# A change to a kernel

A Trainium2 kernel in Tile. Each change is traced through the code before it is run; then its result is given, and at the end why.

## The inputs

From the reference program:

~~~python
D_MODEL = 1024
BATCH = 1
SEQ = 512
DEPTH = 2
DEC_BATCH = 8
DEC_SEQ = 4
PAST_LEN = 256
PAGE_SIZE = 128
MIX = D_MODEL
MIX_A = MIX // 2
H_A = 4
DA = MIX_A // (2 * H_A)
DV_A = 2 * DA
MIX_B = MIX - MIX_A
H_B = 4
DB = MIX_B // H_B
HI = 8
DI = 64
TOPK_MAX = 256
QBLOCK = 128
MIX_C = MIX // 2
MIX_D = MIX - MIX_C
POOL_WINDOWS = (2, 4, 8, 16)
N_POOL_GROUPS = len(POOL_WINDOWS)
C_GROUP = MIX_C // N_POOL_GROUPS
POOL_BUF = max(POOL_WINDOWS) - 1
CHUNK = 128
D_GROUPS = 4
D_GROUP_W = MIX_D // D_GROUPS
D_FF = 4 * D_MODEL
N_EVEN = (DEPTH + 1) // 2
N_ODD = DEPTH // 2
ALPHA = (2 * DEPTH) ** 0.25
BETA = (8 * DEPTH) ** -0.25
EPS = 1e-5
E_SIZES = (2 * H_A * DA, 2 * H_A * DA, H_A * DV_A, H_B * DB, DB, DB, HI * DI, DI, HI)
E_COLS = sum(E_SIZES)
O_COLS = MIX_C + 2 * MIX_D
kernel_name = 'hybrid_diffattn_dsa_pool_sgu_step'
~~~

The reference program's inputs, by name, type and shape:

~~~text
x_prompt: float32 [1, 512, 1024]
x_sample: float32 [8, 4, 1024]
cache_a: float32 [1, 20, 128, 4, 256]
cache_b: float32 [1, 20, 128, 320]
state_pool: float32 [1, 8, 15, 512]
page_table: int32 [8, 2]
w_in_e: float32 [1, 1024, 2888]
lam_e: float32 [1, 4, 64]
subln_g: float32 [1, 128]
w_out_e: float32 [1, 1024, 1024]
w_in_o: float32 [1, 1024, 1536]
w_pool: float32 [1, 4, 128, 128]
pool_scale: float32 [1, 512]
sgu_g: float32 [1, 512]
sgu_b: float32 [1, 512]
w_s: float32 [1, 4, 128, 128]
b_s: float32 [1, 4, 128]
w_out_o: float32 [1, 1024, 1024]
w_mlp1: float32 [2, 1024, 4096]
w_mlp2: float32 [2, 4096, 1024]
ln_g: float32 [2, 2, 1024]
ln_b: float32 [2, 2, 1024]
~~~

## The kernel

This version passes the check below. Parts that the changes do not touch are left out, as marked.

~~~python
import math
from contextlib import ExitStack
import numpy as np
import concourse.bass as bass
import concourse.tile as tile
from concourse import mybir
from concourse._compat import with_exitstack
F32 = mybir.dt.float32
F32R = mybir.dt.float32r
I32 = mybir.dt.int32
AF = mybir.ActivationFunctionType
OP = mybir.AluOpType
AX = mybir.AxisListType
PSUM = bass.MemoryType.PSUM
NEG = -1.0e30
SENT = -3.0e38
BIG = 3.0e38
# ... lines 18 to 24 stand in the diff
    return bass.AP(tensor=ap.tensor, offset=ap.offset, ap=[[0, 128], [1, n]])
@with_exitstack
def step(ctx: ExitStack, tc, I, O):
    nc = tc.nc
# ... lines 29 to 35 stand in the diff
        return p
    def ps_s():
        p = psum.tile([128, 512], F32, name="s", bufs=2)
        return p
    def ps_t():
        p = psum.tile([128, 512], F32, name="t", bufs=2)
        return p
# ... lines 43 to 79 stand in the diff
    ident = consts.tile([128, 128], F32)
# ... lines 81 to 94 stand in the diff
        p0 = c0.enter_context(tc.tile_pool(name="p0", bufs=1))
        NE = 12
# ... lines 97 to 109 stand in the diff
        pt_i = p0.tile([128, 16], I32)
        SP.dma_start(pt_i, bcast_rows(I["page_table"], 16))
        pt_f = p0.tile([128, 16], F32)
        V.tensor_copy(pt_f, pt_i)
        prow = p0.tile([128, 1], F32)
        G.iota(prow, pattern=[[0, 1]], base=0, channel_multiplier=1, allow_small_or_imprecise_dtypes=True)
        rows = p0.tile([128, 16], I32)
        V.tensor_scalar(rows, pt_f, 128.0, prow, op0=OP.mult, op1=OP.add)
        rows64 = p0.tile([64, 16], I32)
        V.tensor_scalar(rows64, pt_f[:64], 64.0, prow[:64], op0=OP.mult, op1=OP.add)
        def gather(out, src, i, r=rows):
# ... lines 121 to 128 stand in the diff
        ldot = p0.tile([128, 2], F32)
        for i in range(2):
            V.tensor_tensor_reduce(out=lscr, in0=lamr[:, 2 * i], in1=lamr[:, 2 * i + 1], scale=1.0, scalar=0.0,
                                   op0=OP.mult, op1=OP.add, accum_out=ldot[:, i:i + 1])
        A.activation(ldot, ldot, AF.Exp)
        nlam = p0.tile([128, 1], F32)
        V.tensor_sub(nlam, ldot[:, 1:2], ldot[:, 0:1])
        V.tensor_scalar(nlam, nlam, -LAM_INIT, None, op0=OP.add)
        g08 = p0.tile([128, 1], F32)
        SP.dma_start(g08, I["subln_g"])
        V.tensor_scalar(g08, g08, 1.0 - LAM_INIT, None, op0=OP.mult)
        S = p0.tile([128, 23, 32], F32)
        wsrc = I["w_in_e"]
        cnt = {"w": 0, "ev": 0}
        def copy_out(out, in_):
            cnt["ev"] += 1
            if cnt["ev"] % 2:
                A.activation(out, in_, AF.Copy)
            else:
                V.tensor_copy(out, in_)
        def eproj(slot, kiw=False):
            if kiw:
# ... lines 151 to 163 stand in the diff
                return e, e2
# ... lines 165 to 170 stand in the diff
        def index_scores(qi):
            L = 128 * (qi + 1)
            pt = ps_t()
            PE.transpose(pt[:, :128], KI[:, 128 * qi:128 * qi + 128], ident)
            V.tensor_scalar(wn[:, qi], pt[:, 64:72], float(np.float32(8 ** -0.5)) * 0.125, None, op0=OP.mult)
            wk = p0.tile([128, L], F32, name=f"wk{qi}")
            work[qi] = wk
            for h in range(8):
                r0 = 64 * (h % 2)
                kk = KI2 if h % 2 else KI
                s = ps_s()
# ... lines 182 to 198 left out
        G.affine_select(m32, m32, pattern=[[-4, 8], [-1, 4]], base=0, channel_multiplier=1,
                        compare_op=OP.is_ge, fill=NEG)
        G.affine_select(m32, m32, pattern=[[4, 8], [0, 4]], base=3, channel_multiplier=-1,
                        compare_op=OP.is_ge, fill=NEG)
# ... lines 203 to 206 left out
        smask = p0.tile([128, 288], F32)
        V.memset(smask[:, :256], 0.0)
        pt = ps_t()
# ... lines 210 to 212 left out
        def sample_index():
# ... lines 214 to 247 left out
            wks = p0.tile([32, 296], F32)
# ... lines 249 to 258 left out
        def soft(s, L, mask, scale, name, sums):
            sm = p0.tile([128, 512], F32, name=name, bufs=2)
            nb = p0.tile([128, 1], F32, name="nb", bufs=4)
            V.tensor_tensor_reduce(out=sm[:, :L], in0=s, in1=mask, scale=-scale, scalar=BIG,
                                   op0=OP.add, op1=OP.min, accum_out=nb)
            A.activation(sm[:, :L], sm[:, :L], AF.Exp, bias=nb, scale=-1.0, accum_out=sums)
            return sm
        def rms_rows(o, r1, n, w):
            on = p0.tile([128, n, 128], F32, name="on" + w)
            V.tensor_mul(on, o, r1[:, :, None].to_broadcast([128, n, 128]))
            sq = p0.tile([128, n, 128], F32, name="relu", bufs=2)
            A.activation(sq, on, AF.Square)
            ss = p0.tile([128, n], F32, name="ss" + w)
            V.tensor_reduce(ss, sq, axis=AX.X, op=OP.add)
            V.tensor_scalar(ss, ss, 1.0 / 128.0, EPS, op0=OP.mult, op1=OP.add)
            G.tensor_tensor(ss, ss, mhalf[:, :n], op=OP.pow)
# ... lines 275 to 281 stand in the diff
            hi, lo = oh[:, ktile, c0_:c1_], ol[:, ktile, c0_:c1_]
            if scale is not None:
                A.activation(hi, src, AF.Copy, scale=scale)
                V.scalar_tensor_tensor(lo, src, scale, hi.bitcast(F32), op0=OP.mult, op1=OP.subtract)
            else:
                A.activation(hi, src, AF.Copy)
                V.tensor_sub(lo, src, hi.bitcast(F32))
        def diff_head(h):
            q = eproj(SQ + h)
            k = eproj(SK + h)
            v = eproj(SV + h)
            SP.dma_start(O["a_p"][h, 0], k)
            SP.dma_start(O["a_p"][h, 1], v)
            return q, k, v
        def diff_attn(h, q, k, v):
# ... lines 297 to 301 left out
            sums = p0.tile([128, 2, 4], F32, name="sums", bufs=2)
            o = ps_o()
            for qi in range(4):
                L = 128 * (qi + 1)
# ... lines 306 to 318 left out
                at = p0.tile([128, 512], F32, name="at", bufs=2)
# ... lines 320 to 323 left out
            r1 = p0.tile([128, 4], F32, name="r1", bufs=2)
            V.reciprocal(r1, sums[:, 0])
            on = rms_rows(o.rearrange("p (a b) -> p a b", a=4), r1, 4, "")
# ... lines 327 to 331 left out
        def sparse_block(qi, QB, KB, vbn):
            L = 128 * (qi + 1)
            mask = tri[:, 384:] if qi == 0 else work[qi]
            o = ps_o()
            for h in range(4):
# ... lines 337 to 345 left out
                at = p0.tile([128, 512], F32, name="at", bufs=2)
                copy_out(at[:, :L], pt[:, :L])
                for j in range(qi + 1):
                    PE.matmul(o[:, 128 * h:128 * h + 128], vbn[:, j], at[:, 128 * j:128 * j + 128],
                              start=j == 0, stop=j == qi)
            oh, ol = OA[qi // 2]
            c0_ = 128 * (qi % 2)
            ov = o.rearrange("p (a b) -> p a b", a=4)
            hi, lo = oh[:, 4:8, c0_:c0_ + 128], ol[:, 4:8, c0_:c0_ + 128]
            A.activation(hi, ov, AF.Copy)
            V.tensor_sub(lo, ov, hi.bitcast(F32))
        QKV = {}
# ... lines 358 to 368 stand in the diff
        SP.dma_start(O["b_p"][1], VB)
        QB = [eproj(SQB + h) for h in range(4)]
        for qi in (1, 2, 3):
            topk(work[qi], 16)
        sample_select(wks)
        pt = ps_t()
        for j in range(4):
            PE.transpose(pt[:, 128 * j:128 * j + 128], VB[:, 128 * j:128 * j + 128], ident)
        vbn = p0.tile([128, 4, 128], F32, name="vbn")
# ... lines 378 to 389 stand in the diff
                PE.transpose(pt[:32, 128 * i:128 * i + 128], S[:, SV + j if j < 4 else SVB], ident)
            V.tensor_copy(vsn[:, a:a + n].rearrange("p a b -> p (a b)"), pt[:32, :128 * n])
        def att_t(e):
            pt = ps_t()
            for g in range(2):
                PE.transpose(pt[:, 128 * g:128 * g + 128], e[:, 128 * g:128 * g + 128], ident)
            PE.transpose(pt[:32, 256:384], e[:, 256:288], ident)
            at = p0.tile([128, 512], F32, name="at", bufs=2)
            A.activation(at[:, :256], pt[:, :256], AF.Copy)
# ... lines 399 to 475 stand in the diff
            for i in range(16):
                s, g = i // 2, i % 2
                PE.matmul(stv[:, g, :, 4 * s:4 * s + 4], kbp[:, s, g],
                          S[:, SQB:SQB + 4, 4 * s:4 * s + 4], start=True, stop=True)
            ssb = p0.tile([128, 2, 2, 128], F32, name="ssb")[:, 0]
            A.activation(ssb.rearrange("p a b -> p (a b)"), st_[:, :256], AF.Copy)
            s_ = ps_s()
            for g in range(2):
                PE.transpose(s_[:, 128 * g:128 * g + 128], ssb[:, g], ident)
            for h in range(4):
                PE.matmul(s_[32 * h:32 * h + 32, 256:288], S[:, SQB + h], S[:, SKB], start=True, stop=True)
# ... lines 487 to 490 left out
            at = att_t(e)
            vbp = p0.tile([128, 8, 2, 128], F32, name="pb")
            for i in range(16):
                gather(vbp[:, i // 2, i % 2], I["cache_vb"], i)
            o = ps_o()
            ov = o[:, :128].rearrange("p (h r) -> p h r", h=4)
            av = at[:, :256].rearrange("p (g h r) -> p g h r", g=2, h=4)
# ... lines 498 to 501 left out
            on_ = ps_t()
            PE.matmul(on_[:, :128], vsn[:, 4], at[:32, 256:384], start=True, stop=True)
            ot = p0.tile([128, 128], F32, name="ot")
# ... lines 505 to 600 stand in the diff
                        compare_op=OP.is_ge, fill=0.0)
        wpl = p2.tile([128, 4, 128], F32)
        SP.dma_start(wpl, I["w_pool"])
        psc = p2.tile([128, 4], F32)
        SP.dma_start(psc, I["pool_scale"])
        bsb = p2.tile([128, 4, 128], F32)
        SP.dma_start(bsb.rearrange("p a b -> p (a b)"), bcast_rows(I["b_s"], 512))
        sgg = p2.tile([128, 512], F32)
        SP.dma_start(sgg, bcast_rows(I["sgu_g"], 512))
        sgb = p2.tile([128, 512], F32)
        SP.dma_start(sgb, bcast_rows(I["sgu_b"], 512))
        wss = p2.tile([32, 4, 32], F32)
        G.memset(wss, 0.0)
        for s in range(8):
            SP.dma_start(wss[4 * s:4 * s + 4, :, 4 * s:4 * s + 4], I["w_s"][0:4, :, 0:4])
        G.affine_select(wss, wss, pattern=[[0, 4], [1, 32]], base=0, channel_multiplier=-1,
                        compare_op=OP.is_ge, fill=0.0)
        rcnt = p2.tile([128, 4, 16], F32)
        for g, w in enumerate(WIN):
            V.memset(rcnt[:, g], 1.0 / w)
            for t in range(w - 1):
                V.memset(rcnt[:, g, t:t + 1], 1.0 / (t + 1))
        xe = p2.tile([128, 4, 16 + 512], F32)
# ... lines 624 to 631 stand in the diff
            V.bn_stats(st6[:n], src)
            V.bn_aggr(mv[:n], st6[:n])
            rs = p2.tile([128, 1], F32, name="rs", bufs=2)
            V.tensor_scalar(rs[:n], mv[:n, 1:2], EPS, None, op0=OP.add)
            G.tensor_tensor(rs[:n], rs[:n], mhalf[:n, 0:1], op=OP.pow)
            V.tensor_scalar(out, src, mv[:n, 0:1], rs[:n], op0=OP.subtract, op1=OP.mult)
            G.tensor_mul(out, out, sgg[:n])
            G.tensor_add(out, out, sgb[:n])
# ... lines 640 to 649 stand in the diff
                pt = ps_t()
                for g in range(4):
                    PE.transpose(pt[:, 128 * g:128 * g + 128], vt[g][:, 128 * b:128 * b + 128], ident)
                vn = p2.tile([128, 512], F32, name="vnn", bufs=2)
                norm_rows(pt, vn, 128)
                p = ps_s()
                for g in range(4):
                    PE.matmul(p[:, 128 * g:128 * g + 128], vn[:, 128 * g:128 * g + 128], wsm[:, g],
                              start=True, stop=True)
# ... lines 659 to 677 stand in the diff
                    step_ *= 2
                V.scalar_tensor_tensor(pl[:, :256], src[:, off:off + 256], 1.0 / w, xe[:, g, base:base + 256],
                                       op0=OP.mult, op1=OP.subtract)
                if hf == 0:
# ... lines 682 to 760 stand in the diff
    parts = [qi]
    for h in (0, 1):
        parts += [q[h:h + 1], k[h:h + 1], v[h:h + 1]]
    parts += [kb, vb, qb]
    for h in (2, 3):
        parts += [q[h:h + 1], k[h:h + 1], v[h:h + 1]]
    d["w_in_e"] = c(np.concatenate(parts, 0))
    d["w_kiw"] = c(w[:, 2816:].reshape(8, 128, 72).transpose(1, 0, 2))
    d["w_out_e"] = c(_tiles(i["w_out_e"][0]))
    d["w_in_o"] = c(_tiles(i["w_in_o"][0]))
    d["w_out_o"] = c(_tiles(i["w_out_o"][0]))
# ... lines 772 to 794 left out
def kernel(**inputs):
    import concourse.bacc as bacc
    from concourse.bass_utils import run_bass_kernel_spmd
    d = _layout({k: np.asarray(v) for k, v in inputs.items()})
    nc = bacc.Bacc("TRN2", target_bir_lowering=False, num_devices=1)
    I = {n: nc.dram_tensor("in_" + n, a.shape, mybir.dt.from_np(a.dtype), kind="ExternalInput").ap()
         for n, a in d.items()}
    O = {n: nc.dram_tensor("out_" + n, s, F32, kind="ExternalOutput").ap() for n, s in _OUT.items()}
    with tile.TileContext(nc) as tc:
        step(tc, I, O)
# ... lines 805 to 813 stand in the diff
    a_s = np.stack([s[:, 0:4], s[:, 4:8]], 2).reshape(1, 8, 4, 4, 256)
    b_s = np.concatenate([s[:, 8], s[:, 9], s[:, 10, :64]], -1).reshape(1, 8, 4, 320)
    pool_p = r["pool_p"].transpose(2, 1, 0).reshape(1, 1, 15, 512)
    pool_s = r["pool_s"].transpose(2, 3, 1, 0).reshape(1, 8, 15, 512)
    v_s = r["v_s"].reshape(1, 8, 4, 512)
    return (y_p, y_s, c(a_p), c(b_p), c(pool_p), c(a_s), c(b_s), c(pool_s), c(v_s))
~~~

## The check

Each version is built for the chip and then run in the instruction-level simulator with its race detector on. The run must end, and the outputs must be finite and agree with the reference within bounds. A version can fail by a data race, a semaphore race, a deadlock, NaN or inf, wrong values, a read of memory that it has not written, or a refusal by the build. The simulator fills memory that was never written with NaN and refuses most reads of bytes that still belong to an earlier tile. Tile gives a tile its slot at its first write; tiles of one tag take their slots in the order in which the code first writes them, while other ready work may be reordered; a deadlock over slots is found when the kernel is built.

## Change 1, to the kernel above

~~~diff
--- before.py
+++ after.py
@@ -18,7 +18,7 @@
 ALPHA = 4.0 ** 0.25
 EPS = 1e-5
 LAM_INIT = 0.8 - 0.6 * math.exp(0.0)
-T = 272
+TH = (256, 288)
 WIN = (2, 4, 8, 16)
 SK, SV, SKB, SVB, SKI, SQ, SQB, SQI = 0, 4, 8, 9, 10, 11, 15, 19
 def bcast_rows(ap, n):
@@ -29,7 +29,7 @@
     V, A, G, PE, SP = nc.vector, nc.scalar, nc.gpsimd, nc.tensor, nc.sync
     consts = ctx.enter_context(tc.tile_pool(name="consts", bufs=1))
     acts = ctx.enter_context(tc.tile_pool(name="acts", bufs=2))
-    wp = ctx.enter_context(tc.tile_pool(name="wp", bufs=4))
+    wp = ctx.enter_context(tc.tile_pool(name="wp", bufs=1))
     psum = ctx.enter_context(tc.tile_pool(name="psum", bufs=1, space=PSUM))
     def pmm():
         p = psum.tile([128, 512], F32, name="mm", bufs=3)
@@ -43,37 +43,48 @@
     def ps_o():
         p = psum.tile([128, 512], F32, name="o", bufs=1)
         return p
-    state = {"n": 0, "wide": None}
-    def piece(src, cols=128):
+    NW = 3
+    state = {"n": 0, "wide": None, "lo": "G"}
+    later = []
+    def flush():
+        while later:
+            later.pop(0)()
+    def piece(src, cols=128, parts=1, dma=None):
         raw = wp.tile([128, 8, 128], F32, name="wraw", bufs=2)
         if cols < 128:
-            G.memset(raw[:, :, cols:], 0.0)
-        SP.dma_start(raw[:, :, :cols], src)
+            V.memset(raw[:, :, cols:], 0.0)
         n = state["n"]
         state["n"] += 1
-        pool, nb = wp, 4
+        pool, nb = wp, NW
         if state["wide"] is not None:
             more, m = state["wide"]
-            if n % (4 + m) >= 4:
+            if n % (NW + m) >= NW:
                 pool, nb = more, m
         hi = pool.tile([128, 8, 128], F32R, name="whi", bufs=nb)
         lo = pool.tile([128, 8, 128], F32R, name="wlo", bufs=nb)
-        A.activation(hi, raw, AF.Copy)
-        G.tensor_sub(lo, raw, hi.bitcast(F32))
+        e = {"G": G, "V": V}[state["lo"][n % len(state["lo"])]]
+        for i in range(parts):
+            k = slice(8 // parts * i, 8 // parts * (i + 1))
+            (dma or SP).dma_start(raw[:, k, :cols], src[:, k])
+            A.activation(hi[:, k], raw[:, k], AF.Copy)
+            e.tensor_sub(lo[:, k], raw[:, k], hi[:, k].bitcast(F32))
+        for _ in range(2):
+            if later:
+                later.pop(0)()
         return hi, lo
     def proj(w, x):
         wh, wl = w
         xh, xl = x
         p = pmm()
-        o = p[:, :T]
+        o = p[:, :xh.shape[2]]
         for k in range(8):
             PE.matmul(o, wh[:, k], xh[:, k], start=k == 0, stop=False)
             PE.matmul(o, wh[:, k], xl[:, k], start=False, stop=False)
             PE.matmul(o, wl[:, k], xh[:, k], start=False, stop=k == 7)
         return o
-    def act_pair(name):
-        h = acts.tile([128, 8, T], F32R, name=name + "h", bufs=2)
-        l = acts.tile([128, 8, T], F32R, name=name + "l", bufs=2)
+    def act_pair(name, hf):
+        h = acts.tile([128, 8, TH[hf]], F32R, name=f"{name}h{hf}", bufs=1)
+        l = acts.tile([128, 8, TH[hf]], F32R, name=f"{name}l{hf}", bufs=1)
         return h, l
     jp = consts.tile([128, 128], I32)
     G.iota(jp, pattern=[[1, 128]], base=0, channel_multiplier=-1)
@@ -81,14 +92,20 @@
     V.tensor_scalar(ident, jp, 0.0, None, op0=OP.is_equal)
     ones = consts.tile([128, 128], F32)
     V.memset(ones, 1.0 / 1024.0)
+    ones8 = consts.tile([128, 128], F32)
+    V.memset(ones8, 1.0 / 128.0)
     epsc = consts.tile([128, 1], F32)
     V.memset(epsc, EPS)
     mhalf = consts.tile([128, 4], F32)
     V.memset(mhalf, -0.5)
     lng = consts.tile([128, 2, 2, 8], F32)
-    SP.dma_start(lng, I["ln_g"])
     lnb = consts.tile([128, 2, 2, 8], F32)
-    SP.dma_start(lnb, I["ln_b"])
+    lnba = consts.tile([128, 2, 2, 8], F32)
+    def ln_consts():
+        SP.dma_start(lng, I["ln_g"])
+        SP.dma_start(lnb, I["ln_b"])
+        G.tensor_scalar(lnba, lnb, ALPHA, None, op0=OP.mult)
+    later.append(ln_consts)
     X = [None, None]
     OA = [None, None]
     with ExitStack() as c0:
@@ -97,13 +114,16 @@
         def etile():
             e = p0.tile([128, 512], F32, name="e", bufs=NE)
             return e
+        state["lo"] = "V"
+        W0 = piece(I["w_in_e"][0], parts=2, dma=A)
         for hf in range(2):
-            X[hf] = act_pair("xa")
-            for k in range(8):
-                raw = etile()[:, :T]
-                SP.dma_start(raw, I["x"][hf][:, k])
-                A.activation(X[hf][0][:, k], raw, AF.Copy)
-                V.tensor_sub(X[hf][1][:, k], raw, X[hf][0][:, k].bitcast(F32))
+            X[hf] = act_pair("xa", hf)
+            n = 1 if hf else 2
+            for k in range(0, 8, n):
+                raw = etile()[:, :n * TH[hf]].rearrange("p (a b) -> p a b", a=n)
+                (A if hf else SP).dma_start(raw, I[f"x{hf}"][:, k:k + n])
+                A.activation(X[hf][0][:, k:k + n], raw, AF.Copy)
+                V.tensor_sub(X[hf][1][:, k:k + n], raw, X[hf][0][:, k:k + n].bitcast(F32))
         tri = p0.tile([128, 512], F32)
         V.memset(tri[:, :384], 0.0)
         V.tensor_scalar(tri[:, 384:], jp, 0.0, NEG, op0=OP.is_gt, op1=OP.mult)
@@ -121,8 +141,10 @@
             G.indirect_dma_start(out=out, out_offset=None, in_=src,
                                  in_offset=bass.IndirectOffsetOnAxis(ap=r[:, i:i + 1], axis=0))
         kx = p0.tile([64, 8, 2, 128], F32, name="pb")
+        def g_kx(i):
+            later.append(lambda: gather(kx[:, i // 2, i % 2], I["cache_i"], i, rows64))
         for i in range(16):
-            gather(kx[:, i // 2, i % 2], I["cache_i"], i, rows64)
+            g_kx(i)
         lamr = p0.tile([128, 4, 64], F32)
         SP.dma_start(lamr.rearrange("p a b -> p (a b)"), bcast_rows(I["lam"], 256))
         lscr = p0.tile([128, 64], F32)
@@ -151,13 +173,14 @@
                 w = piece(I["w_kiw"], 72)
                 e2 = p0.tile([128, 512], F32, name="ki2")
             else:
-                w = piece(wsrc[cnt["w"]])
+                w = W0 if cnt["w"] == 0 else piece(wsrc[cnt["w"]])
                 cnt["w"] += 1
             e = etile()
             for hf in range(2):
                 p = proj(w, X[hf])
                 A.activation(e[:, 256 * hf:256 * hf + 256], p[:, :256], AF.Copy)
-                V.tensor_copy(S[:, slot, 16 * hf:16 * hf + 16], p[:, 256:])
+                if hf:
+                    V.tensor_copy(S[:, slot], p[:, 256:])
                 if kiw:
                     V.tensor_copy(e2[64:128, 256 * hf:256 * hf + 256], p[0:64, :256])
             if kiw:
@@ -165,6 +188,7 @@
             return e
         QI = [eproj(SQI + c) for c in range(4)]
         KI, KI2 = eproj(SKI, kiw=True)
+        state["lo"] = "G"
         SP.dma_start(O["b_p"][2, 0:64], KI[0:64])
         wn = p0.tile([128, 4, 8], F32)
         work = {}
@@ -275,7 +299,7 @@
             V.tensor_mul(on, on, ss[:, :, None].to_broadcast([128, n, 128]))
             return on
         for hf in range(2):
-            OA[hf] = act_pair("ha")
+            OA[hf] = act_pair("ha", hf)
         def split_to(hf, ktile, cols, src, scale=None):
             oh, ol = OA[hf]
             c0_, c1_ = cols
@@ -358,11 +382,13 @@
         for h in range(2):
             QKV[h] = diff_head(h)
             diff_attn(h, *QKV[h])
-            if h == 0:
-                wks = sample_index()
+        flush()
+        wks = sample_index()
         kbp = p0.tile([128, 8, 2, 128], F32, name="pb")
+        def g_kb(i):
+            later.append(lambda: gather(kbp[:, i // 2, i % 2], I["cache_kb"], i))
         for i in range(16):
-            gather(kbp[:, i // 2, i % 2], I["cache_kb"], i)
+            g_kb(i)
         KB = eproj(SKB)
         VB = eproj(SVB)
         SP.dma_start(O["b_p"][0], KB)
@@ -378,12 +404,8 @@
         A.activation(vbn.rearrange("p a b -> p (a b)"), pt, AF.Copy)
         for qi in range(4):
             sparse_block(qi, QB, KB, vbn)
-        for h in (2, 3):
-            QKV[h] = diff_head(h)
-            diff_attn(h, *QKV[h])
-        SP.dma_start(O["kv_s"], S[:, 0:11])
         vsn = p0.tile([32, 5, 128], F32)
-        for a, n in ((0, 4), (4, 1)):
+        def new_values(a, n):
             pt = ps_t()
             for i in range(n):
                 j = a + i
@@ -399,77 +421,15 @@
             V.tensor_copy(at[:32, 256:384], pt[:32, 256:384])
             return at
         def to_oa(ktile, n, src, scale):
-            for hf in range(2):
-                oh, ol = OA[hf]
-                hi, lo = oh[:, ktile:ktile + n, 256:], ol[:, ktile:ktile + n, 256:]
-                i = src.rearrange("p (a b) -> p a b", a=n)[:, :, 16 * hf:16 * hf + 16]
-                if scale is not None:
-                    A.activation(hi, i, AF.Copy, scale=scale)
-                    V.scalar_tensor_tensor(lo, i, scale, hi.bitcast(F32), op0=OP.mult, op1=OP.subtract)
-                else:
-                    A.activation(hi, i, AF.Copy)
-                    V.tensor_sub(lo, i, hi.bitcast(F32))
-        def sample_diff():
-            qz = p0.tile([128, 4, 8, 2, 4], F32)
-            G.memset(qz, 0.0)
-            for m in range(2):
-                for h in range(4):
-                    V.tensor_copy(qz[64 * m:64 * m + 64, h, :, m, :],
-                                  S[64 * m:64 * m + 64, SQ + h].rearrange("p (s t) -> p s t", t=4))
-            st_ = ps_s()
-            stv = st_.rearrange("p (m g r) -> p m g r", m=2, g=2)
-            for i in range(16):
-                s, g = i // 2, i % 2
-                pg = p0.tile([128, 512], F32, name="pg", bufs=4)
-                gather(pg, I["cache_k"], i)
-                for h in range(4):
-                    PE.matmul(stv[:, :, g, 32 * h + 4 * s:32 * h + 4 * s + 4], pg[:, 128 * h:128 * h + 128],
-                              qz[:, h, s].rearrange("p m t -> p (m t)"), start=True, stop=True)
-            ssb = p0.tile([128, 2, 2, 128], F32, name="ssb")
-            A.activation(ssb.rearrange("p a b c -> p (a b c)"), st_, AF.Copy)
-            sums = p0.tile([128, 2], F32, name="ssums")
-            e = []
-            for m in range(2):
-                s = ps_s()
-                for g in range(2):
-                    PE.transpose(s[:, 128 * g:128 * g + 128], ssb[:, m, g], ident)
-                for h in range(4):
-                    PE.matmul(s[32 * h:32 * h + 32, 256:288], S[64 * m:64 * m + 64, SQ + h],
-                              S[64 * m:64 * m + 64, SK + h], start=True, stop=True)
-                e.append(soft(s[:, :288], 288, smask, 0.125, f"sm{m}", sums[:, m:m + 1]))
-            c = p0.tile([128, 1], F32, name="c", bufs=2)
-            V.reciprocal(c, sums[:, 1:2])
-            V.scalar_tensor_tensor(c, c, nlam, sums[:, 0:1], op0=OP.mult, op1=OP.mult)
-            V.scalar_tensor_tensor(e[0][:, :288], e[1][:, :288], c, e[0][:, :288], op0=OP.mult, op1=OP.add)
-            at = att_t(e[0])
-            o = ps_o()
-            pgs = []
-            for i in range(16):
-                s, g = i // 2, i % 2
-                pg = p0.tile([128, 512], F32, name="pg", bufs=4)
-                gather(pg, I["cache_v"], i)
-                pgs.append(pg)
-                if g:
-                    for h in range(4):
-                        c0_ = 32 * h + 4 * s
-                        for g2 in range(2):
-                            PE.matmul(o[:, c0_:c0_ + 4], pgs[i - 1 + g2][:, 128 * h:128 * h + 128],
-                                      at[:, 128 * g2 + c0_:128 * g2 + c0_ + 4], start=g2 == 0, stop=g2 == 1)
-            on_ = ps_t()
-            for h in range(4):
-                PE.matmul(on_[:, 32 * h:32 * h + 32], vsn[:, h], at[:32, 256 + 32 * h:288 + 32 * h],
-                          start=True, stop=True)
-            ot = p0.tile([128, 128], F32, name="ot")
-            A.activation(ot, o[:, :128], AF.Copy)
-            V.tensor_add(ot, ot, on_[:, :128])
-            pt = ps_t()
-            PE.transpose(pt[:, :128], ot, ident)
-            r1 = p0.tile([128, 1], F32, name="r1s")
-            V.reciprocal(r1, sums[:, 0:1])
-            on = rms_rows(pt[:, None, :128], r1, 1, "s")
-            pt = ps_t()
-            PE.transpose(pt[:, :128], on[:, 0], ident)
-            to_oa(0, 4, pt[:, :128], g08)
+            oh, ol = OA[1]
+            hi, lo = oh[:, ktile:ktile + n, 256:], ol[:, ktile:ktile + n, 256:]
+            i = src.rearrange("p (a b) -> p a b", a=n)
+            if scale is not None:
+                A.activation(hi, i, AF.Copy, scale=scale)
+                V.scalar_tensor_tensor(lo, i, scale, hi.bitcast(F32), op0=OP.mult, op1=OP.subtract)
+            else:
+                A.activation(hi, i, AF.Copy)
+                V.tensor_sub(lo, i, hi.bitcast(F32))
         def sample_sparse():
             st_ = ps_s()
             stv = st_[:, :256].rearrange("p (g h r) -> p g h r", g=2, h=4)
@@ -505,96 +465,187 @@
             A.activation(ot, o[:, :128], AF.Copy)
             V.tensor_add(ot, ot, on_[:, :128])
             to_oa(4, 4, ot, None)
+        flush()
+        new_values(4, 1)
         sample_sparse()
+        for h in (2, 3):
+            QKV[h] = diff_head(h)
+            diff_attn(h, *QKV[h])
+        SP.dma_start(O["kv_s"], S[:, 0:11])
+        new_values(0, 4)
+        def sample_diff():
+            qz = p0.tile([128, 4, 8, 2, 4], F32)
+            G.memset(qz, 0.0)
+            for m in range(2):
+                for h in range(4):
+                    V.tensor_copy(qz[64 * m:64 * m + 64, h, :, m, :],
+                                  S[64 * m:64 * m + 64, SQ + h].rearrange("p (s t) -> p s t", t=4))
+            st_ = ps_s()
+            stv = st_.rearrange("p (m g r) -> p m g r", m=2, g=2)
+            for i in range(16):
+                s, g = i // 2, i % 2
+                pg = p0.tile([128, 512], F32, name="pg", bufs=8)
+                gather(pg, I["cache_k"], i)
+                for h in range(4):
+                    PE.matmul(stv[:, :, g, 32 * h + 4 * s:32 * h + 4 * s + 4], pg[:, 128 * h:128 * h + 128],
+                              qz[:, h, s].rearrange("p m t -> p (m t)"), start=True, stop=True)
+            vpg = []
+            for t_ in ("xah0", "xal0", "xah1", "xal1"):
+                t = acts.tile([128, 4, 512], F32, name=t_, bufs=1)
+                for i in range(4):
+                    gather(t[:, i], I["cache_v"], len(vpg))
+                    vpg.append(t[:, i])
+            ssb = p0.tile([128, 2, 2, 128], F32, name="ssb")
+            A.activation(ssb.rearrange("p a b c -> p (a b c)"), st_, AF.Copy)
+            sums = p0.tile([128, 2], F32, name="ssums")
+            e = []
+            for m in range(2):
+                s = ps_s()
+                for g in range(2):
+                    PE.transpose(s[:, 128 * g:128 * g + 128], ssb[:, m, g], ident)
+                for h in range(4):
+                    PE.matmul(s[32 * h:32 * h + 32, 256:288], S[64 * m:64 * m + 64, SQ + h],
+                              S[64 * m:64 * m + 64, SK + h], start=True, stop=True)
+                e.append(soft(s[:, :288], 288, smask, 0.125, f"sm{m}", sums[:, m:m + 1]))
+            c = p0.tile([128, 1], F32, name="c", bufs=2)
+            V.reciprocal(c, sums[:, 1:2])
+            V.scalar_tensor_tensor(c, c, nlam, sums[:, 0:1], op0=OP.mult, op1=OP.mult)
+            V.scalar_tensor_tensor(e[0][:, :288], e[1][:, :288], c, e[0][:, :288], op0=OP.mult, op1=OP.add)
+            at = att_t(e[0])
+            o = ps_o()
+            for s in range(8):
+                for h in range(4):
+                    c0_ = 32 * h + 4 * s
+                    for g in range(2):
+                        PE.matmul(o[:, c0_:c0_ + 4], vpg[2 * s + g][:, 128 * h:128 * h + 128],
+                                  at[:, 128 * g + c0_:128 * g + c0_ + 4], start=g == 0, stop=g == 1)
+            on_ = ps_t()
+            for h in range(4):
+                PE.matmul(on_[:, 32 * h:32 * h + 32], vsn[:, h], at[:32, 256 + 32 * h:288 + 32 * h],
+                          start=True, stop=True)
+            ot = p0.tile([128, 128], F32, name="ot")
+            A.activation(ot, o[:, :128], AF.Copy)
+            V.tensor_add(ot, ot, on_[:, :128])
+            pt = ps_t()
+            PE.transpose(pt[:, :128], ot, ident)
+            r1 = p0.tile([128, 1], F32, name="r1s")
+            V.reciprocal(r1, sums[:, 0:1])
+            on = rms_rows(pt[:, None, :128], r1, 1, "s")
+            pt = ps_t()
+            PE.transpose(pt[:, :128], on[:, 0], ident)
+            to_oa(0, 4, pt[:, :128], g08)
         sample_diff()
     p1 = ctx.enter_context(tc.tile_pool(name="p1", bufs=1, reuse_waits="tile"))
     Z = []
     for hf in range(2):
-        z = p1.tile([128, 8, T], F32, name=f"z{hf}")
-        SP.dma_start(z, I["x"][hf])
+        z = p1.tile([128, 8, TH[hf]], F32, name=f"z{hf}")
+        SP.dma_start(z, I[f"x{hf}"])
+        G.tensor_scalar(z, z, ALPHA, None, op0=OP.mult)
         Z.append(z)
-    def newton_rsqrt(var):
-        v = p1.tile([128, T], F32, name="nv")
-        V.tensor_scalar(v, var, EPS, None, op0=OP.add)
-        r = p1.tile([128, T], F32, name="nr")
-        A.activation(r, v, AF.Sqrt)
-        V.reciprocal(r, r)
-        t = p1.tile([128, T], F32, name="nt")
-        V.tensor_mul(t, r, r)
-        V.scalar_tensor_tensor(t, t, -0.5, v, op0=OP.mult, op1=OP.mult)
-        V.scalar_tensor_tensor(r, t, 1.5, r, op0=OP.add, op1=OP.mult)
-        return r
-    def layernorm(hf, l, i, out=None):
-        z = Z[hf]
-        acc = p1.tile([128, T], F32, name="acc")
-        G.tensor_add(acc, z[:, 0], z[:, 1])
-        for m in range(2, 8):
-            G.tensor_add(acc, acc, z[:, m])
-        mu = ps_o()
-        PE.matmul(mu[:, :T], ones, acc, start=True, stop=True)
-        V.tensor_sub(z, z, mu[:, None, :T].to_broadcast([128, 8, T]))
-        sa = p1.tile([128, 2, T], F32, name="sa")
-        for a in range(2):
-            sq = p1.tile([128, 4, T], F32, name="sq1")
-            A.activation(sq, z[:, 4 * a:4 * a + 4], AF.Square)
-            V.tensor_reduce(sa[:, a], sq.rearrange("p m t -> p t m"), axis=AX.X, op=OP.add)
-        va = ps_o()
-        for a in range(2):
-            PE.matmul(va[:, :T], ones, sa[:, a], start=a == 0, stop=a == 1)
-        r = newton_rsqrt(va[:, :T])
-        if out is None:
-            X[hf] = act_pair("xa")
-            xh, xl = X[hf]
+    def lnt(name, hf, bufs=1):
+        t = p1.tile([128, TH[hf]], F32, name=f"{name}{hf}", bufs=bufs)
+        return t
+    class Norm:
+        def __init__(self, hf, l, i):
+            self.hf, self.l, self.i = hf, l, i
+        def add(self, m, p):
+            hf = self.hf
+            z = Z[hf][:, m]
+            V.tensor_add(z, z, p)
+            if m == 0:
+                pv = ps_o()[:, :TH[hf]]
+                PE.matmul(pv, ones8, z, start=True, stop=True)
+                self.pv = lnt("pv", hf)
+                A.activation(self.pv, pv, AF.Copy)
+                V.tensor_sub(z, z, self.pv)
+                for j in range(1, 8):
+                    G.tensor_sub(Z[hf][:, j], Z[hf][:, j], self.pv)
+                self.q = lnt("q", hf)
+                A.activation(self.q, z, AF.Square)
+                self.acc = lnt("acc", hf)
+                return
+            G.tensor_add(self.acc, z, Z[hf][:, 0] if m == 1 else self.acc)
+            sq = lnt("sq", hf, 2)
+            A.activation(sq, z, AF.Square)
+            V.tensor_add(self.q, self.q, sq)
+        def finish(self, out=None):
+            hf, l, i = self.hf, self.l, self.i
+            n = TH[hf]
+            z = Z[hf]
+            pm = ps_o()[:, :n]
+            PE.matmul(pm, ones, self.acc, start=True, stop=True)
+            pq = ps_s()[:, :n]
+            PE.matmul(pq, ones, self.q, start=True, stop=True)
+            mu = lnt("mu", hf)
+            A.activation(mu, pm, AF.Copy)
+            msq = lnt("sq", hf, 2)
+            A.activation(msq, pm, AF.Square)
+            v = lnt("pv", hf)
+            V.scalar_tensor_tensor(v, pq, EPS, msq, op0=OP.add, op1=OP.subtract)
+            r = lnt("acc", hf)
+            A.activation(r, v, AF.Sqrt)
+            V.reciprocal(r, r)
+            t = lnt("q", hf)
+            V.tensor_mul(t, r, r)
+            V.scalar_tensor_tensor(t, t, -0.5, v, op0=OP.mult, op1=OP.mult)
+            V.scalar_tensor_tensor(r, t, 1.5, r, op0=OP.add, op1=OP.mult)
+            if out is None:
+                X[hf] = act_pair("xa", hf)
+                xh, xl = X[hf]
+            for m in range(8):
+                g, b = lng[:, l, i, m:m + 1], lnb[:, l, i, m:m + 1]
+                zm = z[:, m]
+                (G if m % 2 else V).tensor_sub(zm, zm, mu)
+                V.scalar_tensor_tensor(zm, zm, g, r, op0=OP.mult, op1=OP.mult)
+                if out is None:
+                    A.activation(xh[:, m], zm, AF.Identity, bias=b)
+                    V.scalar_tensor_tensor(xl[:, m], zm, b, xh[:, m].bitcast(F32), op0=OP.add, op1=OP.subtract)
+                    A.activation(zm, zm, AF.Identity, bias=lnba[:, l, i, m:m + 1], scale=ALPHA)
+                else:
+                    A.activation(zm, zm, AF.Identity, bias=b)
+                    if m % 2:
+                        SP.dma_start(out[:, m - 1:m + 1], z[:, m - 1:m + 1])
+    def out_proj(src, x, hf, norm, W=None):
         for m in range(8):
-            g, b = lng[:, l, i, m:m + 1], lnb[:, l, i, m:m + 1]
-            V.scalar_tensor_tensor(z[:, m], z[:, m], g, r, op0=OP.mult, op1=OP.mult)
-            if out is None:
-                A.activation(xh[:, m], z[:, m], AF.Identity, bias=b)
-            V.tensor_scalar(z[:, m], z[:, m], b, None, op0=OP.add)
-            if out is None:
-                V.tensor_sub(xl[:, m], z[:, m], xh[:, m].bitcast(F32))
-        if out is not None:
-            SP.dma_start(out, z)
-    def add_z(hf, m, p, first):
-        z = Z[hf][:, m]
-        if first:
-            V.scalar_tensor_tensor(z, z, ALPHA, p, op0=OP.mult, op1=OP.add)
-        else:
-            V.tensor_add(z, z, p)
-    def out_proj(src, x):
-        W = [piece(src[m]) for m in range(8)]
-        for hf in range(2):
-            for m in range(8):
-                add_z(hf, m, proj(W[m], x[hf]), True)
-    def mlp(l):
+            norm.add(m, proj(W[m] if W else piece(src[m]), x[hf]))
+    def mlp(l, out=None):
         for c in range(4):
             W = [piece(I["w_mlp1"][l, 8 * c + m]) for m in range(8)]
             H = [None, None]
             for hf in range(2):
-                H[hf] = act_pair("ha")
+                H[hf] = act_pair("ha", hf)
                 for m in range(8):
                     p = proj(W[m], X[hf])
-                    t = p1.tile([128, T], F32, name="rl", bufs=3)
+                    t = lnt("rl", hf, 2)
                     A.activation(t, p, AF.Relu)
                     V.tensor_mul(t, t, t)
                     A.activation(H[hf][0][:, m], t, AF.Copy)
                     V.tensor_sub(H[hf][1][:, m], t, H[hf][0][:, m].bitcast(F32))
             W = [piece(I["w_mlp2"][l, c, m]) for m in range(8)]
             for hf in range(2):
+                norm = Norm(hf, l, 1)
                 for m in range(8):
-                    add_z(hf, m, proj(W[m], H[hf]), c == 0)
+                    p = proj(W[m], H[hf])
+                    if c < 3:
+                        V.tensor_add(Z[hf][:, m], Z[hf][:, m], p)
+                    else:
+                        norm.add(m, p)
+                if c == 3:
+                    norm.finish(out=out[hf] if out else None)
     cw = ExitStack()
-    state["wide"] = cw.enter_context(tc.tile_pool(name="w0", bufs=1, reuse_waits="tile")), 6
-    out_proj(I["w_out_e"], OA)
+    state["lo"] = "VG"
+    state["wide"] = cw.enter_context(tc.tile_pool(name="w0", bufs=1, reuse_waits="tile")), 7
     for hf in range(2):
-        layernorm(hf, 0, 0)
+        n_ = Norm(hf, 0, 0)
+        out_proj(I["w_out_e"], OA, hf, n_)
+        n_.finish()
+    state["lo"] = "G"
     mlp(0)
-    for hf in range(2):
-        layernorm(hf, 0, 1)
     cw.close()
     with ExitStack() as c1:
         p2 = c1.enter_context(tc.tile_pool(name="p2", bufs=1, reuse_waits="tile"))
         state["wide"] = p2, 2
+        state["lo"] = "VG"
         wsm = p2.tile([128, 4, 128], F32)
         SP.dma_start(wsm, I["w_s"])
         G.affine_select(wsm, wsm, pattern=[[0, 4], [1, 128]], base=0, channel_multiplier=-1,
@@ -624,8 +675,7 @@
         V.memset(xe[:, :, :16], 0.0)
         xs = p2.tile([128, 4, 8, 19], F32)
         SP.dma_start(xs[:, :, :, 0:15], I["state"])
-        C = [act_pair("ha") for _ in range(2)]
-        vs = p2.tile([128, 4, 32], F32)
+        C = [act_pair("ha", hf) for hf in range(2)]
         def norm_rows(src, out, n):
             st6 = p2.tile([128, 6], F32, name="st6", bufs=2)
             mv = p2.tile([128, 2], F32, name="mv", bufs=2)
@@ -640,10 +690,9 @@
         def vgelu(hf):
             vt = []
             for g in range(4):
-                p = proj(WV[g], X[hf])
-                t = p2.tile([128, T], F32, name="vt", bufs=4)
+                p = proj(piece(I["w_in_o"][8 + g]), X[hf])
+                t = p2.tile([128, 288], F32, name="vt", bufs=4)[:, :TH[hf]]
                 A.activation(t, p, AF.Gelu_apprx_tanh)
-                G.tensor_copy(vs[:, g, 16 * hf:16 * hf + 16], t[:, 256:])
                 vt.append(t)
             out = []
             for b in range(2):
@@ -659,19 +708,34 @@
                 t = p2.tile([128, 4, 128], F32, name="gt", bufs=4)
                 V.tensor_add(t, p.rearrange("p (a b) -> p a b", a=4), bsb)
                 out.append(t)
+            if hf:
+                out.append(sample_gate(vt))
             return out
+        def sample_gate(vt):
+            pt = ps_t()
+            for g in range(4):
+                PE.transpose(pt[:32, 128 * g:128 * g + 128], vt[g][:, 256:], ident)
+            vns = p2.tile([32, 512], F32)
+            norm_rows(pt[:32], vns, 32)
+            SP.dma_start(O["v_s"], vns)
+            p = ps_s()
+            for g in range(4):
+                PE.matmul(p[:, 32 * g:32 * g + 32], vns[:, 128 * g:128 * g + 128], wss[:, g], start=True, stop=True)
+            gs = p2.tile([128, 4, 8, 4], F32)
+            for g in range(4):
+                V.tensor_add(gs[:, g], p[:, 32 * g:32 * g + 32].rearrange("p (s t) -> p s t", t=4),
+                             bsb[:, g, None, 0:4].to_broadcast([128, 8, 4]))
+            return gs
         def pooling(hf):
             for g, w in enumerate(WIN):
-                p = proj(WX[g], X[hf])
+                p = proj(piece(I["w_in_o"][g]), X[hf])
                 base = 16 + 256 * hf
                 A.activation(xe[:, g, base:base + 256], p[:, :256], AF.Copy)
-                A.activation(xs[:, g, 4 * hf:4 * hf + 4, 15:19],
-                             p[:, 256:].rearrange("p (s t) -> p s t", t=4), AF.Copy)
-                pl = p2.tile([128, T], F32, name="pl", bufs=2)
+                pl = p2.tile([128, 288], F32, name="pl", bufs=2)[:, :TH[hf]]
                 src, off, step_ = xe[:, g], base, 1
                 while step_ < w:
                     need = 256 + (w - 2 * step_)
-                    a = p2.tile([128, T], F32, name="wa", bufs=2)
+                    a = p2.tile([128, 272], F32, name="wa", bufs=2)
                     lo = off + 256 - need
                     V.tensor_add(a[:, :need], src[:, lo:lo + need], src[:, lo - step_:lo - step_ + need])
                     src, off = a, need - 256
@@ -682,79 +746,63 @@
                     t = p2.tile([128, 16], F32, name="wh", bufs=2)
                     V.tensor_mul(t, src[:, off:off + 16], rcnt[:, g])
                     V.tensor_sub(pl[:, :16], t, xe[:, g, 16:32])
-                xg = xs[:, g, 4 * hf:4 * hf + 4]
-                src, off, step_ = xg, 15, 1
-                while step_ < w:
-                    need = 4 + (w - 2 * step_)
-                    a = p2.tile([128, 4, 19], F32, name="wb", bufs=2)
-                    lo = off + 4 - need
-                    V.tensor_add(a[:, :, :need], src[:, :, lo:lo + need], src[:, :, lo - step_:lo - step_ + need])
-                    src, off = a, need - 4
-                    step_ *= 2
-                V.scalar_tensor_tensor(pl[:, 256:].rearrange("p (s t) -> p s t", t=4), src[:, :, off:off + 4],
-                                       1.0 / w, xg[:, :, 15:19], op0=OP.mult, op1=OP.subtract)
-                q = ps_s()
-                PE.matmul(q[:, :T], wpl[:, g], pl, start=True, stop=True)
+                if hf:
+                    xg = xs[:, g]
+                    A.activation(xg[:, :, 15:19], p[:, 256:].rearrange("p (s t) -> p s t", t=4), AF.Copy)
+                    src, off, step_ = xg, 15, 1
+                    while step_ < w:
+                        need = 4 + (w - 2 * step_)
+                        a = p2.tile([128, 8, 19], F32, name="wb", bufs=2)
+                        lo = off + 4 - need
+                        V.tensor_add(a[:, :, :need], src[:, :, lo:lo + need],
+                                     src[:, :, lo - step_:lo - step_ + need])
+                        src, off = a, need - 4
+                        step_ *= 2
+                    V.scalar_tensor_tensor(pl[:, 256:].rearrange("p (s t) -> p s t", t=4), src[:, :, off:off + 4],
+                                           1.0 / w, xg[:, :, 15:19], op0=OP.mult, op1=OP.subtract)
+                q = ps_s()[:, :TH[hf]]
+                PE.matmul(q, wpl[:, g], pl, start=True, stop=True)
                 hi, lo_ = C[hf][0][:, g], C[hf][1][:, g]
-                A.activation(hi, q[:, :T], AF.Copy, scale=psc[:, g:g + 1])
-                V.scalar_tensor_tensor(lo_, q[:, :T], psc[:, g:g + 1], hi.bitcast(F32),
+                A.activation(hi, q, AF.Copy, scale=psc[:, g:g + 1])
+                V.scalar_tensor_tensor(lo_, q, psc[:, g:g + 1], hi.bitcast(F32),
                                        op0=OP.mult, op1=OP.subtract)
-        WV = [piece(I["w_in_o"][8 + g]) for g in range(4)]
-        GT = [None, None]
+        def gating(hf, gt):
+            for g in range(4):
+                p = proj(piece(I["w_in_o"][4 + g]), X[hf])
+                u = p2.tile([128, 288], F32, name="u", bufs=2)[:, :TH[hf]]
+                A.activation(u, p, AF.Gelu_apprx_tanh)
+                for b in range(2):
+                    V.tensor_mul(u[:, 128 * b:128 * b + 128], u[:, 128 * b:128 * b + 128], gt[b][:, g])
+                if hf:
+                    V.tensor_mul(u[:, 256:], u[:, 256:], gt[2][:, g].rearrange("p s t -> p (s t)"))
+                A.activation(C[hf][0][:, 4 + g], u, AF.Copy)
+                V.tensor_sub(C[hf][1][:, 4 + g], u, C[hf][0][:, 4 + g].bitcast(F32))
         for hf in range(2):
-            GT[hf] = vgelu(hf)
-        WX = [piece(I["w_in_o"][g]) for g in range(4)]
-        for hf in range(2):
+            gt = vgelu(hf)
             pooling(hf)
-        pt = ps_t()
-        for g in range(4):
-            PE.transpose(pt[:32, 128 * g:128 * g + 128], vs[:, g], ident)
-        vns = p2.tile([32, 512], F32)
-        norm_rows(pt[:32], vns, 32)
-        SP.dma_start(O["v_s"], vns)
+            gating(hf, gt)
         SP.dma_start(O["pool_p"], xe[:, :, 16 + 497:])
         SP.dma_start(O["pool_s"], xs[:, :, :, 4:19])
-        p = ps_s()
-        for g in range(4):
-            PE.matmul(p[:, 32 * g:32 * g + 32], vns[:, 128 * g:128 * g + 128], wss[:, g], start=True, stop=True)
-        gs = p2.tile([128, 4, 8, 4], F32)
-        for g in range(4):
-            V.tensor_add(gs[:, g], p[:, 32 * g:32 * g + 32].rearrange("p (s t) -> p s t", t=4),
-                         bsb[:, g, None, 0:4].to_broadcast([128, 8, 4]))
-        WU = [piece(I["w_in_o"][4 + g]) for g in range(4)]
-        for hf in range(2):
-            for g in range(4):
-                p = proj(WU[g], X[hf])
-                u = p2.tile([128, T], F32, name="u", bufs=2)
-                A.activation(u, p, AF.Gelu_apprx_tanh)
-                for b in range(2):
-                    V.tensor_mul(u[:, 128 * b:128 * b + 128], u[:, 128 * b:128 * b + 128], GT[hf][b][:, g])
-                V.tensor_mul(u[:, 256:], u[:, 256:],
-                             gs[:, g, 4 * hf:4 * hf + 4].rearrange("p s t -> p (s t)"))
-                A.activation(C[hf][0][:, 4 + g], u, AF.Copy)
-                V.tensor_sub(C[hf][1][:, 4 + g], u, C[hf][0][:, 4 + g].bitcast(F32))
-    state["wide"] = ctx.enter_context(tc.tile_pool(name="w1", bufs=1, reuse_waits="tile")), 6
-    out_proj(I["w_out_o"], C)
+    state["wide"] = ctx.enter_context(tc.tile_pool(name="w1", bufs=1, reuse_waits="tile")), 7
+    state["lo"] = "G"
+    W = [piece(I["w_out_o"][m]) for m in range(8)]
     for hf in range(2):
-        layernorm(hf, 1, 0)
-    mlp(1)
-    for hf in range(2):
-        layernorm(hf, 1, 1, out=O["y"][hf])
-_OUT = {"y": (2, 128, 8, T), "a_p": (4, 2, 128, 512), "b_p": (3, 128, 512), "kv_s": (128, 11, 32),
+        n_ = Norm(hf, 1, 0)
+        out_proj(None, C, hf, n_, W)
+        n_.finish()
+    mlp(1, out=(O["y0"], O["y1"]))
+_OUT = {"y0": (128, 8, 256), "y1": (128, 8, 288), "a_p": (4, 2, 128, 512), "b_p": (3, 128, 512), "kv_s": (128, 11, 32),
         "pool_p": (128, 4, 15), "pool_s": (128, 4, 8, 15), "v_s": (32, 512)}
 def _tiles(w, order=None):
     n = w.shape[1] // 128
     return w.reshape(8, 128, n, 128).transpose(2, 1, 0, 3)
-def _halves(xp, xs):
-    out = []
-    for h in range(2):
-        x = np.concatenate([xp[256 * h:256 * h + 256], xs[4 * h:4 * h + 4].reshape(16, 1024)], 0)
-        out.append(x.T.reshape(8, 128, T).transpose(1, 0, 2))
-    return np.stack(out)
+def _feat(x):
+    return x.T.reshape(8, 128, -1).transpose(1, 0, 2)
 def _layout(i):
     c = np.ascontiguousarray
     d = {}
-    d["x"] = c(_halves(i["x_prompt"][0], i["x_sample"]))
+    d["x0"] = c(_feat(i["x_prompt"][0, :256]))
+    d["x1"] = c(_feat(np.concatenate([i["x_prompt"][0, 256:], i["x_sample"].reshape(32, 1024)], 0)))
     w = i["w_in_e"][0]
     t = _tiles(w[:, :2816])
     q, k, v, qb, kb, vb, qi = (t[0:4], t[4:8], t[8:12], t[12:16], t[16:17], t[17:18], t[18:22])
@@ -805,9 +853,9 @@
     r = run_bass_kernel_spmd(nc, [{"in_" + n: a for n, a in d.items()}], core_ids=[0]).results[0]
     r = {n: np.asarray(r["out_" + n]) for n in _OUT}
     c = np.ascontiguousarray
-    y = r["y"].transpose(0, 3, 2, 1).reshape(2, T, 1024)
-    y_p = c(y[:, :256].reshape(1, 512, 1024))
-    y_s = c(y[:, 256:].reshape(8, 4, 1024))
+    y = np.concatenate([r["y0"], r["y1"]], -1).transpose(2, 1, 0).reshape(544, 1024)
+    y_p = c(y[:512].reshape(1, 512, 1024))
+    y_s = c(y[512:].reshape(8, 4, 1024))
     a_p = r["a_p"].transpose(3, 0, 1, 2).reshape(1, 1, 512, 4, 256)
     b_p = np.concatenate([r["b_p"][0].T, r["b_p"][1].T, r["b_p"][2, :64].T], -1).reshape(1, 1, 512, 320)
     s = r["kv_s"].transpose(2, 1, 0)
~~~

### Trace

1. Hunks in order.
- `T = 272` becomes `TH = (256, 288)`.
- `wp` gets default bufs 1. `NW = 3` slots for `whi`/`wlo`.
- `later`/`flush` defer closures. `piece` loads in parts and picks G or V for `lo`.
- `proj` takes its width from `xh.shape[2]`. `act_pair` gets per-half tags `xah0`, `xal0`, `xah1`, `xal1` and the `ha` four, bufs 1.
- `ones8`, `lnba` and `ln_consts` are new. `W0` is preloaded. `x0`/`x1` are loaded through `e` tiles.
- `kx` and `kbp` gathers are deferred. `S` is written only in half 1. `sample_index` moves after head 1, `sample_sparse` before heads 2 and 3, and `vsn` is filled in two calls.
- `sample_diff` gets `pg` bufs 8, and `cache_v` goes into the `xa` tags.
- `Norm` replaces `layernorm`. `mlp`, `out_proj`, the odd layer, the outputs and the host layout follow.

2. Layout. `x0` is 256 prompt columns. `x1` is 256 prompt plus 32 sample columns in (s,t) order. Output `y` concatenates 256+288=544 and splits at 512, which matches. `S[:, slot]` is [128,32] and `p[:, 256:]` of a 288-wide result is 32 wide. `to_oa` writes `OA[1]` columns 256:288 from [128,4,32]. `split_to` and `sparse_block` use columns below 256 in both halves. Shapes agree.

3. Input load. Half 0 takes four `e` tiles with n=2 (2*256=512 floats, a full tile). Half 1 takes eight of 288. That is twelve tiles against `NE = 12`, so none waits on another load. `W0` is `piece(w_in_e[0])`; the first `eproj` uses it while `cnt["w"]` is 0, then reads `wsrc[1]`. No weight is skipped.

4. Are the deferred `kx` gathers all traced before their reader? `W0`'s piece pops only `ln_consts`, appended earlier, so `lng`, `lnb` and `lnba` are written at the start. Then sixteen closures are queued. Pieces for QI 1..3 and KI pop 8, head 0 pops 6, head 1 pops the last 2. `flush()` precedes `sample_index()` anyway. `g_kx(i)` binds its own `i`.

5. `kbp` shares tag `pb`. Its first gather is traced at the KB piece, after `sample_index`. Six pieces (KB, VB, four QB) pop 12, and `flush()` before `sample_sparse()` emits the other 4. `vbp` is first written after the matmuls with `kbp` are traced. Tag order kx, kbp, vbp equals use order, so no cycle over slots. The body of `sample_index` is left out; its S inputs (QI, KI slots) exist by then.

6. `vsn`: `new_values(4, 1)` gives j=4, source `S[:, SVB]`, written by `eproj(SVB)`; `sample_sparse` reads `vsn[:, 4]`. `new_values(0, 4)` runs after head 3 has filled the SV slots, and `sample_diff` reads 0..3. The `kv_s` DMA also stands after head 3. All eleven slots are written.

7. Do the `cache_v` tiles clobber X? Tags are 8192, 8192, 9216 and 9216 bytes; [128,4,512] F32 is 8192, so it fits. The last reads of X are head 3's projections, traced earlier, so the gathers wait for those matmuls. Sixteen entries: `vpg[2*s+g]` runs 0..15. The next `xa` tiles come in `finish`, after the `o` matmuls. In `o`, each column's g=0 start and g=1 stop are adjacent; a later start clears bits, not data, so finished columns stay.

8. Weight slots. With wide 7 the period is 10. Eight consecutive n take at most 3 from `wp` and at most 7 from the wide pool, so a list of 8 held over both halves fits. This covers `mlp` and the final `W`. In p2 the period is 5 and each piece is used at once. In p0 three slots serve single pieces. `cw.close()` comes with no piece before `p2` takes over.

9. `piece`: `raw[:, k, :cols]` against `src[:, k]` gives [128,8,72] for `w_kiw`, with columns 72.. zeroed by V. With parts=2, slices are 0:4 and 4:8. `V.tensor_sub` has both SBUF inputs at partition 0, the safe case for two SBUF inputs in the Trainium skill's VectorE page. A DMA issued from ACT is ordinary HWDGE.

10. `Norm.add`, m=0: z0 gets p, `pv` is its mean with `ones8` = 1/128, and all eight blocks lose `pv`. A shift common to all features leaves layernorm unchanged. `q` = z0². At m=1, `acc` = z1+z0, its first write; at m=2..7 it adds itself. So `acc` and `q` each hold eight blocks. Blocks 1..7 are shifted before their `p` is added, and sums commute.

11. `finish`: v = (E[z²]+EPS) - mean². Does it cancel badly? The pivot removes most of the mean, so the subtraction is of a small square. One PSUM operand (`pq`) is given to V, which is legal. The reused tags: `pv` was last read at m=0's subtractions, `acc` and `q` by the two matmuls; `v`, `r`, `t` are distinct tags. The Newton step reads v, r and t, all live.

12. Residual scale. z is multiplied by ALPHA at load. In `finish` the last activation gives ALPHA*zm + ALPHA*b via `lnba`, after `xh` and `xl` have read zm. The old `first` factor is thereby replaced exactly once per residual. With `out` given, zm+b goes out in pairs at odd m, covering 0..7 after both activations.

13. PSUM: mm 3, s 2, t 2, o 1 makes eight banks. `pm` uses o and `pq` uses s. The `pv` copy out of o is traced before `pm`.

14. Odd layer. `vt` for half 1 is 288 wide; `[:, 256:]` transposes to [32,128]. `gt[2][:, g]` is [128,8,4]. `gt` has 4 slots for 2+2 tiles. `need` peaks at 270, under 272. The `xs` tails are written per g in half 1, before `pool_s` goes out. Half 0 of `xe` precedes half 1.

15. Space with p2 open: wp 32768, acts 69632, p1 17408+17408, consts about 2500, p2 about 66000, total about 205700 against about 212,800. With w0: about 197000. In p0, wp loses 8192, `pg` gains 8192, and consts gain 640; the full total cannot be formed because lines are left out.

16. No fault was found. The riskiest new access is the `cache_v` gathers into the `xa` slots; the tag order with `diff_head(h)` traced before `sample_diff()` closes it. Remaining risk lies in left-out lines (a stale `T`, p0 space) and in the one-pass variance. The forecast is a pass.

Verdict before the run: it passes the check (chance of passing: 83 in 100).

### Result

The version passed the check.

## Why change 1 passed

A near version read memory that it had not written, or went out of bounds:

~~~text
RuntimeError: Attempt to read data for sbuf tensor pb_162 (id: 40) accessed memory that's uninitialized
~~~

From that version to this one:

~~~diff
--- before.py
+++ after.py
@@ -47,4 +47,7 @@
     state = {"n": 0, "wide": None, "lo": "G"}
     later = []
+    def flush():
+        while later:
+            later.pop(0)()
     def piece(src, cols=128, parts=1, dma=None):
         raw = wp.tile([128, 8, 128], F32, name="wraw", bufs=2)
@@ -380,6 +383,6 @@
             QKV[h] = diff_head(h)
             diff_attn(h, *QKV[h])
-            if h == 0:
-                wks = sample_index()
+        flush()
+        wks = sample_index()
         kbp = p0.tile([128, 8, 2, 128], F32, name="pb")
         def g_kb(i):
@@ -463,4 +466,5 @@
             V.tensor_add(ot, ot, on_[:, :128])
             to_oa(4, 4, ot, None)
+        flush()
         new_values(4, 1)
         sample_sparse()
~~~

The easiest place to break is the deferred gathering into the `pb` tiles. `piece` runs at most two closures from `later` per call, so the number of gathers issued depends on how many pieces precede the reader.

For `kx`, sixteen closures are queued. The first `eproj` uses `W0` and pops none. The other three QI pieces and KI pop 8, head 0 pops 6, and head 1's first piece pops the last 2. The near version called `sample_index()` under `if h == 0:`, when only 14 of 16 gathers were traced. For `kbp`, the pieces for KB, VB and four QB pop 12, so 4 gathers were missing at `sample_sparse()`.

The message names `pb_162`. Both tiles carry the name `pb`; likely it is `kx`, whose reader is traced first, though the reading lines of `sample_index` are not printed. The new lines close both places: `flush()` with `wks = sample_index()` after both heads, and `flush()` before `sample_sparse()`.

The rule comes from the check and the message: most reads of unwritten bytes are refused, as this one was. From the code, a queued closure is no instruction until it is popped, so no dependency can make an earlier-traced reader wait for it.

The trace in hindsight. The forecast was right. Steps 4 and 5 decided it: they counted 8, 6 and 2 for `kx`, and 12 popped plus 4 flushed for `kbp`, and named the `flush()` before each reader. Step 16 ranked the `cache_v` gathers as riskiest, while the near version shows that the `pb` gathers were the tighter place. The pass settles the doubts left there for this check: a stale `T`, p0 space and the one-pass variance. Steps 5 and 15 touched left-out lines, the body of `sample_index` and the p0 total, and said so. Behaviour on a chip was not run.

To carry over. When loads are put in a queue that a helper drains a few at a time, count the drains before each reader, leaving out calls that skip the helper, and look for a full flush wherever the count can fall short.
